# A change to a kernel

A Trainium2 kernel in Tile for eight cores. Each change is traced through the code before it is run; then its result is given, and at the end why.

## The inputs

From the reference program:

~~~python
D_MODEL = 1024
BATCH = 1
SEQ = 1024
DEPTH = 1
ATT_HEADS = 8
HEAD_DIM = 64
ATT_WIDTH = ATT_HEADS * HEAD_DIM
CONV_GROUPS = 8
CONV_WIDTH = D_MODEL - ATT_WIDTH
CONV_K = 3
FFN_CONV_K = 3
D_FF = 2816
Q_BLOCK = 128
RMS_EPS = 1e-6
IN_COLS = 3 * ATT_WIDTH + 3 * CONV_WIDTH + 2 * D_MODEL
IN_SPLITS = (ATT_WIDTH, 2 * ATT_WIDTH, 3 * ATT_WIDTH,
             3 * ATT_WIDTH + CONV_WIDTH, 3 * ATT_WIDTH + 2 * CONV_WIDTH,
             3 * ATT_WIDTH + 3 * CONV_WIDTH, 3 * ATT_WIDTH + 3 * CONV_WIDTH + D_MODEL)
kernel_name = "hybrid_stickbreak_shortconv_convffn"
_drawn_inputs = setup_float32
def setup_float32(seed: int = 0) -> dict:
    key = jax.random.key(0)
    ks = jax.random.split(key, 14)
    f32 = jnp.float32
    def nrm(k, shape, fan_in):
        return jax.random.normal(k, shape, f32) * (fan_in ** -0.5)
    def gain(k):
        return 1.0 + 0.05 * jax.random.normal(k, (DEPTH, D_MODEL), f32)
    return {
        "x": jax.random.normal(ks[0], (BATCH, SEQ, D_MODEL), f32),
        "norm_mix_pre": gain(ks[1]),
        "w_in": nrm(ks[2], (DEPTH, D_MODEL, IN_COLS), D_MODEL),
        "conv_mix_w": nrm(ks[3], (DEPTH, CONV_K, CONV_WIDTH), CONV_K),
        "w_att_branch": nrm(ks[4], (DEPTH, ATT_WIDTH, D_MODEL), ATT_WIDTH),
        "w_conv_branch": nrm(ks[5], (DEPTH, CONV_WIDTH, D_MODEL), CONV_WIDTH),
        "w_out": nrm(ks[6], (DEPTH, D_MODEL, D_MODEL), D_MODEL),
        "norm_mix_post": gain(ks[7]),
        "norm_ffn_pre": gain(ks[8]),
        "w_up": nrm(ks[9], (DEPTH, D_MODEL, 2 * D_FF), D_MODEL),
        "conv_ffn_w": nrm(ks[10], (DEPTH, FFN_CONV_K, 2 * D_FF), FFN_CONV_K),
        "w_down": nrm(ks[11], (DEPTH, D_FF, D_MODEL), D_FF),
        "norm_ffn_post": gain(ks[12]),
    }
def setup_float32(seed=0):
    import zlib
    import numpy as np
    out = dict(_drawn_inputs(seed))
    spreads = {}
    factors = {}
    for name, (base, spread) in spreads.items():
        noise = np.random.default_rng([zlib.crc32(name.encode()), seed]).standard_normal(out[name].shape)
        drawn = base * np.exp(spread * noise) if base else spread * noise
        out[name] = __import__('jax').numpy.asarray(drawn.astype(out[name].dtype))
    for name, factor in factors.items():
        out[name] = (out[name] * factor).astype(out[name].dtype)
    return out
def setup_inputs():
    return {k: jnp.asarray(v).astype(jnp.bfloat16) for k, v in setup_float32(0).items()}
~~~

## The kernel

This version passes the check below.

~~~python
import numpy as np
import concourse.bass as bass
from concourse import mybir
from concourse import masks
from concourse.libnrt import PhysicalAddress, get_dma_mask_from_physical, logical_to_physical_core_id
from concourse.replica_groups import get_hbm_peer
dt = mybir.dt
BF = dt.bfloat16
F32 = dt.float32
AF = mybir.ActivationFunctionType
ALU = mybir.AluOpType
ENG = mybir.EngineType
GROUPS = [list(range(8))]
EPS = 1e-6
NB = 66
def input_shard_spec():
    return {"conv_mix_w": (None, None, ("core_a", "core_b", "hbm")), "w_down": (None, "hbm", None)}
def overlap(ap2d, col0, n, stride, width):
    part = list(ap2d.ap)[0]
    return bass.AP(ap2d.tensor, ap2d.offset + col0, [list(part), [stride, n], [1, width]])
def kernel(tc, ins, outs):
    with tc.manual_schedule(engines={ENG.Pool, ENG.SP}):
        body(tc, ins, outs)
def body(tc, ins, outs):
    nc = tc.nc
    x, w_in, w_up, w_down = ins["x"], ins["w_in"], ins["w_up"], ins["w_down"]
    out = outs[0]
    V, S, T, G = nc.vector, nc.scalar, nc.tensor, nc.gpsimd
    pid = nc.sync.partition_id()
    maskdram = nc.inline_tensor(
        np.array([[0.0] * 2 + [1.0] * 2] + [[1.0] * 4] * 7, dtype=np.float32), name="halo_mask")
    def after(later, earlier):
        tc.add_manual_dep(
            later.ins, earlier.ins.name,
            mybir.DependencyInfo(mybir.DependencyClass.Sync, mybir.DependencyReason.DATA),
            reason="pace the weight stream")
    def behind(later, earlier):
        tc.add_manual_dep(
            later.ins, earlier.ins.name,
            mybir.DependencyInfo(mybir.DependencyClass.NoSync, mybir.DependencyReason.DATA),
            reason="issue order")
        return later
    loads = []
    def wload(o, i, lag=4):
        d = nc.sync.dma_start(out=o, in_=i)
        if len(loads) >= lag:
            after(d, loads[-lag])
        loads.append(d)
        return d
    with tc.sbuf_pool(name="keep", bufs=1) as keep, tc.sbuf_pool(name="big", bufs=1) as big, \
            tc.psum_pool(name="ps", bufs=1) as ps:
        def bank(tag, bufs, dtype=F32, cols=512):
            return ps.tile([128, cols], dtype, tag=tag, bufs=bufs, name=tag)
        mm = lambda dtype=F32, cols=512: bank("mm", 2, dtype, cols)
        cur = [0]
        def at(off, shape, dtype, name):
            n = int(np.prod(shape[1:])) * (4 if dtype == F32 else 2)
            cur[0] = off + (n + 31) // 32 * 32
            return big.tile(shape, dtype, name=name, offset=off)
        nxt = lambda shape, dtype, name: at(cur[0], shape, dtype, name)
        R0, R1, R2 = 0, 16384, 32768
        hall = [[at(R0 + 8192 * h + 4096 * q, [128, 8, 4, 64], BF, f"hall{h}{q}") for q in range(2)] for h in range(2)]
        cur[0] = R1
        wT = [nxt([128, 8, 128], BF, f"wT{i}") for i in range(5)]
        xo = nxt([128, 1024], BF, "xo")
        xn = nxt([128, 1024], BF, "xn")
        hmine = [[nxt([128, 4, 64], BF, f"hmine{h}{q}") for q in range(2)] for h in range(2)]
        cur[0] = R2
        wac = nxt([128, 8, 1024], BF, "wac")
        wo = nxt([128, 8, 1024], BF, "wo")
        wu = [nxt([128, 2, 8, 256 if j < 5 else 128], BF, f"wu{j}") for j in range(6)]
        wd = [nxt([128, 1024], BF, f"wd{j}") for j in range(11)]
        R4 = cur[0]
        qz = nxt([128, 1024], BF, "qz")
        kz = nxt([128, 1024], BF, "kz")
        vcb = nxt([128, 1024], BF, "vcb")
        vtok = nxt([128, 8, 128], BF, "vtok")
        cv = nxt([128, 1024], BF, "cv")
        ut = nxt([128, 1026], BF, "ut")
        es = [nxt([128, 512], F32, f"e{i}") for i in range(3)]
        sps = [nxt([128, 512], BF, f"sp{i}") for i in range(3)]
        ws = [nxt([128, 512], BF, f"w{i}") for i in range(3)]
        tss = [nxt([128, 512], BF, f"ts{i}") for i in range(2)]
        ident = keep.tile([128, 128], BF, name="ident")
        onesm = keep.tile([128, 128], BF, name="onesm")
        onesm4 = keep.tile([128, 128], BF, name="onesm4")
        g_postB = keep.tile([128, 8, NB], BF, name="g_postB")
        g_ffnB = keep.tile([128, 8, NB], BF, name="g_ffnB")
        pairm = keep.tile([128, 128], F32, name="pairm")
        vecs = keep.tile([128, 160], F32, name="vecs")
        epsc = keep.tile([128, 1], F32, name="epsc")
        xT = keep.tile([128, 2, 8, NB], BF, name="xT")
        x1T = keep.tile([128, 2, 8, NB], BF, name="x1T")
        h2 = [keep.tile([128, 2, 8, NB], BF, name=f"h2_{h}") for h in range(2)]
        frecv = [keep.tile([128, 512], BF, name=f"frecv{h}") for h in range(2)]
        x1tok = [keep.tile([128, 512], BF, name=f"x1tok{h}") for h in range(2)]
        g_fpost = keep.tile([128, 512], BF, name="g_fpost")
        oc = keep.tile([128, 1026], BF, name="oc")
        gs = keep.tile([128, 2, 1026], BF, name="gs")
        ocin = [keep.tile([128, 8, NB], BF, name=f"ocin{h}") for h in range(2)]
        gsin = [keep.tile([128, 2, 8, NB], BF, name=f"gsin{h}") for h in range(2)]
        ntri = keep.tile([128, 128], BF, name="ntri")
        nones = keep.tile([128, 128], BF, name="nones")
        m01 = keep.tile([128, 128], BF, name="m01")
        mneg = keep.tile([128, 128], BF, name="mneg")
        s1 = keep.tile([90, 128], BF, name="s1")
        s3 = keep.tile([3, 128], BF, name="s3")
        cmix = keep.tile([128, 3], F32, name="cmix")
        hm4 = keep.tile([4, 1], F32, name="hm4")
        xh = keep.tile([4, 1024], BF, name="xh")
        ssq = keep.tile([128, 2], F32, name="ssq")
        rstd = keep.tile([128, 1], F32, name="rstd")
        s0 = keep.tile([8, 128], BF, name="s0")
        g_pre = keep.tile([128, 8], F32, name="g_pre")
        g_post = vecs[:, 8:16]
        g_ffn = vecs[:, 16:24]
        def cw(i, c):
            o = 24 + 33 * (c // 11) + 11 * i + c % 11
            return vecs[:, o:o + 1]
        apid = S.partition_id()
        nc.sync.dma_start(out=xo[0:64, :], in_=x[0, bass.ds(pid * 64, 64), :])
        S.dma_start(out=xo[64:128, :], in_=x[0, bass.ds(apid * 64 + 512, 64), :])
        S.preload_act_table_set("natural_log_exp_and_others")
        V.memset(s3[:], 0.0)
        V.memset(s1[:], 0.0)
        g8 = lambda nm: ins[nm][0].rearrange("(a b) -> a b", b=128)
        nc.sync.dma_start(out=s0[:], in_=g8("norm_mix_pre"))
        def win(t, half, c0, n):
            src = w_in[0].rearrange("(k p) c -> p k c", p=128)
            return wload(wT[t][:, :, half: half + n], src[:, :, bass.ds(c0, n)], lag=6)
        win(0, 0, pid * 64, 64)
        win(0, 64, pid * 64 + 512, 64)
        win(1, 0, pid * 64 + 1024, 64)
        win(1, 64, pid * 64 + 1536, 64)
        pb = pid % 2
        with tc.collective(replica_groups=GROUPS, shared_outs=[t[:] for hh in hall for t in hh], sems=4, stream="h") as cc:
            masks.make_identity(nc, ident[:])
            V.memset(epsc[:], EPS)
            V.memset(onesm[:], 1.0 / 1024)
            V.memset(onesm4[:], 1.0 / 4096)
            masks.make_lower_triangular(nc, ntri[:], val=-1.0, diag=True)
            G.memset(nones[:], -1.0)
            G.memset(m01[:], 1.0)
            G.affine_select(out=m01[:], in_=m01[:], pattern=[[1, 128]], compare_op=ALU.is_gt,
                            fill=0.0, base=0, channel_multiplier=-1)
            G.memset(mneg[:], 0.0)
            G.affine_select(out=mneg[:], in_=mneg[:], pattern=[[1, 128]], compare_op=ALU.is_gt,
                            fill=-1e30, base=0, channel_multiplier=-1)
            V.memset(oc[:, 0:2], 0.0)
            V.memset(ut[:, 0:2], 0.0)
            V.memset(qz[64:128, :], 0.0)
            V.memset(kz[64:128, :], 0.0)
            V.memset(vtok[:, :, 64:128], 0.0)
            V.memset(gs[:, :, 0:2], 0.0)
            pv0 = bank("av", 2, BF, 1024)
            T.transpose(pv0[:, 0:8], s0[:], ident[0:8, 0:8])
            V.tensor_copy(g_pre[:], pv0[:, 0:8])
            for h in range(2):
                R = slice(64 * h, 64 * h + 64)
                S.activation(xn[R, 0:512], xo[R, 0:512], AF.Square, accum_out=ssq[R, 0:1])
                V.scalar_tensor_tensor(xn[R, 512:1024], xo[R, 512:1024], 1.0, xo[R, 512:1024], op0=ALU.mult, op1=ALU.mult,
                                       accum_out=ssq[R, 1:2])
                V.tensor_tensor(rstd[R], ssq[R, 0:1], ssq[R, 1:2], op=ALU.add)
                S.activation(rstd[R], rstd[R], AF.Ln, bias=epsc[R], scale=1.0 / 1024)
                S.activation(rstd[R], rstd[R], AF.Exp, scale=-0.5)
                V.tensor_scalar(xn[R], xo[R], rstd[R], None, op0=ALU.mult)
                pt = mm(BF, 512)
                for k in range(8):
                    T.transpose(pt[:, k * 64:(k + 1) * 64], xn[R, k * 128:(k + 1) * 128], ident[R, R])
                for q in range(2):
                    hm = V.tensor_tensor(hmine[h][q][:], pt[:, 256 * q:256 * q + 256].rearrange("p (k t) -> p k t", t=64),
                                         g_pre[:, 4 * q:4 * q + 4].unsqueeze(2).to_broadcast([128, 4, 64]), op=ALU.mult)
                    inc = cc.remote_dma_broadcast_einops(
                        hall[h][q][:].rearrange("p r k t -> p r (k t)"), hmine[h][q][:].rearrange("p k t -> p (k t)"),
                        remote_sem=cc.sems[2 * h + q], repeat="R p f -> S p R f")
            for h in range(2):
                for q in range(2):
                    cc.wait_inc(cc.sems[2 * h + q], inc, acquire=[hall[h][q][:]])
        scratch = bank("av", 2)
        for _ in range(10):
            T.matmul(scratch[:, 0:256], hmine[0][0][:, 0:2, :].rearrange("p a b -> p (a b)"),
                     hmine[0][0][:].rearrange("p a b -> p (a b)"), start=True, stop=True)
        def small_vectors():
            pv = mm(BF, 1024)
            T.transpose(pv[:, 0:90], s1[:], ident[0:90, 0:90])
            T.transpose(pv[:, 156:159], s3[:], ident[0:3, 0:3])
            d = V.tensor_copy(vecs[:, 0:90], pv[:, 0:90])
            tc.add_manual_dep(d.ins, hm.ins.name, mybir.DependencyInfo(
                mybir.DependencyClass.NoSync, mybir.DependencyReason.DATA), reason="behind the first norm")
            V.tensor_copy(cmix[:], pv[:, 156:159])
            V.tensor_scalar(g_postB[:], g_post.unsqueeze(2).to_broadcast([128, 8, NB]), 0.5, None, op0=ALU.mult)
            V.tensor_copy(g_ffnB[:], g_ffn.unsqueeze(2).to_broadcast([128, 8, NB]))
        d = win(2, 0, pid * 64 + 2048, 64)
        after(d, hm)
        win(2, 64, pid * 64 + 2560, 64)
        win(3, 0, pid * 128 + 3072, 128)
        win(4, 0, pid * 128 + 4096, 128)
        nc.sync.dma_start(out=xh[0:2, :], in_=x[0, bass.ds((pid * 64 + 1022) % 1024, 2), :])
        nc.sync.dma_start(out=xh[2:4, :], in_=x[0, bass.ds(pid * 64 + 510, 2), :])
        nc.sync.dma_start(out=hm4[:], in_=maskdram[bass.ds(pid, 1), :].rearrange("a b -> b a"))
        nc.sync.dma_start(out=s1[8:16, :], in_=g8("norm_mix_post"))
        nc.sync.dma_start(out=s1[16:24, :], in_=g8("norm_ffn_pre"))
        nc.sync.dma_start(out=s3[:, 64:128], in_=ins["conv_mix_w"][0, :, :])
        cfw = ins["conv_ffn_w"][0].rearrange("i (c b) -> i c b", b=128)
        for part in range(2):
            for i in range(3):
                c0 = 24 + 33 * part + 11 * i
                nc.sync.dma_start(out=s1[c0:c0 + 11, :], in_=cfw[i, bass.ds(pb * 11 + 22 * part, 11), :])
        for r in range(0, 8, 2):
            wload(wac[0:64, r:r + 2, :], ins["w_att_branch"][0].rearrange("(r c) n -> c r n", c=64)[:, r:r + 2, :])
            wload(wac[64:128, r:r + 2, :], ins["w_conv_branch"][0].rearrange("(r c) n -> c r n", c=64)[:, r:r + 2, :])
        for b in range(2):
            wload(g_fpost[64 * b:64 * b + 64, :],
                  ins["norm_ffn_post"][0:1, 512 * b:512 * b + 512].to_broadcast([64, 512]))
        for k in range(8):
            wload(wo[:, k, :], ins["w_out"][0].rearrange("(k p) n -> p k n", p=128)[:, k, :])
        upv = w_up[0].rearrange("(k p) c -> p k c", p=128)
        for j in range(6):
            n = 256 if j < 5 else 128
            for part in range(2):
                for kk in range(0, 8, 4):
                    wload(wu[j][:, part, kk:kk + 4], upv[:, kk:kk + 4, bass.ds(pb * 1408 + 2816 * part + 256 * j, n)])
        for j in range(11):
            wload(wd[j][:], w_down[0, 128 * j:128 * (j + 1), :])
        def proj(t, h):
            p = mm()
            for k in range(8):
                T.matmul(p[:].rearrange("p (r t) -> p r t", t=64), wT[t][:, k, :], hall[h][k // 4][:, :, k % 4, :],
                         start=(k == 0), stop=(k == 7))
            return p
        cnt = {"e": 0, "sp": 0, "w": 0, "ts": 0}
        def rot(lst, key):
            cnt[key] += 1
            return lst[(cnt[key] - 1) % len(lst)]
        gate_ops = []
        def gates(h):
            for gi in range(2):
                p = proj(3 + gi, h)
                g = S.activation(gs[:, gi, 2 + 512 * h: 514 + 512 * h], p[:], AF.Tanh, scale=0.5)
                behind(g, gate_set)
                gate_ops.append(g)
        def exchange_gates(h):
            with tc.collective(replica_groups=GROUPS, shared_outs=[gsin[h][:]], sems=1, stream=f"g{h}") as cc:
                inc = 0
                for gi in range(2):
                    inc += cc.remote_dma_broadcast_einops(
                        gsin[h][:, gi], overlap(gs[:, gi], 512 * h, 8, 64, NB),
                        remote_sem=cc.sems[0], rearrange="R p S f -> S p R f")
                cc.wait_inc(cc.sems[0], inc, acquire=[gsin[h][:]])
        def exchange_heads(h):
            with tc.collective(replica_groups=GROUPS, shared_outs=[ocin[h][:]], sems=1, stream=f"o{h}") as cc:
                inc = cc.remote_dma_broadcast_einops(
                    ocin[h][:], overlap(oc[:], 512 * h, 8, 64, NB),
                    remote_sem=cc.sems[0], rearrange="R p S f -> S p R f")
                cc.wait_inc(cc.sems[0], inc, acquire=[ocin[h][:]])
        L, H = slice(0, 64), slice(64, 128)
        def qkv(h):
            t0 = 512 * h
            c = slice(t0, t0 + 512)
            p = proj(0, h)
            S.mul(qz[L, c], p[L, :], 0.125)
            V.tensor_copy(kz[L, c], p[H, :])
            p = proj(1, h)
            V.tensor_copy(vcb[:, c], p[:])
            pvt = mm(BF, 512)
            for j in range(4):
                T.transpose(pvt[:, j * 64:(j + 1) * 64], vcb[L, t0 + 128 * j: t0 + 128 * (j + 1)], ident[0:64, 0:64])
            V.tensor_copy(vtok[:, 4 * h:4 * h + 4, 0:64], pvt[:, 0:256].rearrange("p (j d) -> p j d", d=64))
        last_exp = [None]
        rs_set, rs_ops, gelus = [], [], []
        def table_set(name, *earlier):
            d = S.preload_act_table_set(name)
            for e in earlier:
                behind(d, e)
            return d
        def attention(h):
            t0 = 512 * h
            top = 4 * h + 3
            av = bank("av", 2)
            prev = None
            for i in range(top, -1, -1):
                c0 = max(0, 128 * (i - 4 * h))
                diag = i >= 4 * h
                n = 512 - c0
                cs = slice(c0, 512)
                ki = kz[:, 128 * i:128 * (i + 1)]
                qi = qz[:, t0 + c0: t0 + 512]
                z = bank("z", 2)
                T.matmul(z[:, cs], ki, qi, start=True, stop=True)
                e = rot(es, "e")
                S.activation(e[:, cs], z[:, cs], AF.Exp)
                S.activation(e[:, cs], e[:, cs], AF.Ln, bias=1.0)
                sp = rot(sps, "sp")
                V.scalar_tensor_tensor(sp[:, cs], e[:, cs], 40.0, z[:, cs], op0=ALU.min, op1=ALU.max)
                if diag:
                    V.tensor_tensor(sp[:, c0:c0 + 128], sp[:, c0:c0 + 128], m01[:], op=ALU.mult)
                P = bank("P", 2)
                T.matmul(P[:, cs], ki, qi, start=True, stop=False)
                if diag:
                    T.matmul(P[:, c0:c0 + 128], ident[:], mneg[:], start=False, stop=False)
                if prev is not None:
                    pc = max(0, 128 * (i + 1 - 4 * h))
                    T.matmul(P[:, pc:512], nones[:], prev[:, pc:512], start=False, stop=False)
                T.matmul(P[:, cs], ntri[:], sp[:, cs], start=False, stop=True)
                w = rot(ws, "w")
                last_exp[0] = S.activation(w[:, cs], P[:, cs], AF.Exp)
                vi = vtok[:, i, :]
                if diag:
                    T.matmul(av[:, c0:c0 + 128], vi, w[:, c0:c0 + 128], start=(i == top), stop=False)
                    if n > 128:
                        T.matmul(av[:, c0 + 128:512], vi, w[:, c0 + 128:512], start=False, stop=(i == 0))
                else:
                    T.matmul(av[:], vi, w[:], start=False, stop=(i == 0))
                if i > 0:
                    if prev is None:
                        prev = sp
                    else:
                        nt = rot(tss, "ts")
                        pc = max(0, 128 * (i + 1 - 4 * h))
                        V.tensor_tensor(nt[:, pc:512], prev[:, pc:512], sp[:, pc:512], op=ALU.add)
                        if pc > c0:
                            V.tensor_copy(nt[:, c0:pc], sp[:, c0:pc])
                        prev = nt
            V.tensor_copy(oc[0:64, 2 + t0:2 + t0 + 512], av[0:64, :])
        def conv(h):
            t0 = 512 * h
            p = proj(2, h)
            c = cv[H, t0:t0 + 512]
            V.tensor_copy(c, p[0:64, :])
            V.tensor_tensor(ut[H, 2 + t0:514 + t0], p[H, :], c, op=ALU.mult)
            V.tensor_scalar(c, ut[H, t0:t0 + 512], cmix[H, 0:1], None, op0=ALU.mult)
            V.scalar_tensor_tensor(c, ut[H, t0 + 1:t0 + 513], cmix[H, 1:2], c, op0=ALU.mult, op1=ALU.add)
            V.scalar_tensor_tensor(c, ut[H, t0 + 2:t0 + 514], cmix[H, 2:3], c, op0=ALU.mult, op1=ALU.add)
            V.tensor_tensor(oc[H, 2 + t0:514 + t0], c, vcb[H, t0:t0 + 512], op=ALU.mult)
        def residual():
            behind(V.tensor_scalar(xh[:], xh[:], hm4[:], None, op0=ALU.mult), last_exp[0])
            pr = mm(BF, 1024)
            for k in range(8):
                T.transpose(pr[:, k * 128:(k + 1) * 128], xo[:, k * 128:(k + 1) * 128], ident[:])
            V.tensor_copy(xT[:, :, :, 2:NB], pr[:].rearrange("p (k h t) -> p h k t", h=2, t=64))
            pr2 = mm(BF, 1024)
            for k in range(8):
                T.transpose(pr2[:, k * 4:(k + 1) * 4], xh[:, k * 128:(k + 1) * 128], ident[0:4, 0:4])
            V.tensor_copy(xT[:, :, :, 0:2], pr2[:, 0:32].rearrange("p (k h t) -> p h k t", h=2, t=2))
        def newton_rsqrt(ms, n):
            v, y, t = [keep.tile([128, NB], F32, name=f"rs{i}", tag=f"rs{i}", bufs=1)[:, 0:n] for i in range(3)]
            V.tensor_scalar(v, ms, EPS, None, op0=ALU.add)
            V.tensor_scalar(y.bitcast(dt.int32), v.bitcast(dt.int32), -0.5, 1597463007.0, op0=ALU.mult, op1=ALU.add)
            for _ in range(3):
                V.scalar_tensor_tensor(t, v, -0.5, y, op0=ALU.mult, op1=ALU.mult)
                V.tensor_tensor(t, t, y, op=ALU.mult)
                V.scalar_tensor_tensor(y, t, 1.5, y, op0=ALU.add, op1=ALU.mult)
            return y
        def rsqrt(ms, n, scale=1.0):
            r = keep.tile([128, NB], F32, name="r", tag="r", bufs=4)[:, 0:n]
            behind(S.activation(r, ms, AF.Ln, bias=epsc[:], scale=scale), rs_set[-1])
            rs_ops.append(S.activation(r, r, AF.Exp, scale=-0.5))
            return r
        def mid(h):
            mg = keep.tile([128, 8, NB], BF, name=f"mg{h}")
            for b in range(2):
                ya, yc = bank("z", 2), bank("P", 2)
                for c in range(4):
                    ct = 4 * b + c
                    for r in range(8):
                        T.matmul(ya[:, c * NB:(c + 1) * NB], wac[0:64, r, ct * 128:(ct + 1) * 128], ocin[h][0:64, r, :],
                                 start=(r == 0), stop=(r == 7))
                        T.matmul(yc[:, c * NB:(c + 1) * NB], wac[64:128, r, ct * 128:(ct + 1) * 128], ocin[h][64:128, r, :],
                                 start=(r == 0), stop=(r == 7))
                v3 = lambda p: p[:, 0:4 * NB].rearrange("p (c t) -> p c t", t=NB)
                t1 = keep.tile([128, 4, NB], BF, name="t1", tag="t1", bufs=2)
                t2 = keep.tile([128, 4, NB], BF, name="t2", tag="t2", bufs=2)
                for gi, (t, y) in enumerate(((t1, ya), (t2, yc))):
                    V.scalar_tensor_tensor(t[:], gsin[h][:, gi, 4 * b:4 * b + 4, :], 1.0, v3(y), op0=ALU.add, op1=ALU.mult)
                V.tensor_tensor(mg[:, 4 * b:4 * b + 4, :], t1[:], t2[:], op=ALU.add)
            ms = bank("av", 2)
            m2 = [bank("z", 2), bank("P", 2)]
            for kb in range(2):
                for b in range(2):
                    for c in range(4):
                        ct = 4 * b + c
                        for k in range(4 * kb, 4 * kb + 4):
                            T.matmul(m2[b][:, c * NB:(c + 1) * NB], wo[:, k, ct * 128:(ct + 1) * 128], mg[:, k, :],
                                     start=(k == 0 and c == 0), stop=(k == 7 and c == 3))
            m2g = keep.tile([128, 8, NB], F32, name="m2g", tag="m2g", bufs=1)
            for b in range(2):
                sq = keep.tile([128, 4 * NB], BF, name="sq", tag="sq", bufs=2)
                S.activation(sq[:], m2[b][:, 0:4 * NB], AF.Square)
                V.tensor_tensor(m2g[:, 4 * b:4 * b + 4, :], m2[b][:, 0:4 * NB].rearrange("p (c t) -> p c t", t=NB),
                                g_postB[:, 4 * b:4 * b + 4, :], op=ALU.mult)
                for c in range(4):
                    T.matmul(ms[:, 0:NB], onesm4[:], sq[:, c * NB:(c + 1) * NB],
                             start=(b == 0 and c == 0), stop=(b == 1 and c == 3))
            r1 = rsqrt(ms[:, 0:NB], NB)
            ms2 = bank("av", 2)
            x1h = x1T[:, h]
            for b in range(2):
                a = keep.tile([128, 4, NB], BF, name="aa", tag="aa", bufs=2)
                cs = slice(4 * b, 4 * b + 4)
                V.tensor_tensor(a[:], m2g[:, cs, :], r1.unsqueeze(1).to_broadcast([128, 4, NB]), op=ALU.mult)
                V.tensor_tensor(x1h[:, cs, :], a[:], xT[:, h, cs, :], op=ALU.add)
                sq = keep.tile([128, 4, NB], BF, name="sq", tag="sq", bufs=2)
                S.activation(sq[:], x1h[:, cs, :], AF.Square)
                for c in range(4):
                    T.matmul(ms2[:, 0:NB], onesm[:], sq[:, c, :],
                             start=(b == 0 and c == 0), stop=(b == 1 and c == 3))
            r2 = rsqrt(ms2[:, 0:NB], NB)
            hg = keep.tile([128, 8, NB], BF, name="hg", tag="hg", bufs=1)
            V.tensor_tensor(hg[:], x1h, g_ffnB[:], op=ALU.mult)
            V.tensor_tensor(h2[h][:, 0], hg[:], r2.unsqueeze(1).to_broadcast([128, 8, NB]), op=ALU.mult)
        def to_pair(dst, src, name):
            with tc.collective(replica_groups=GROUPS, shared_outs=[dst], sems=1, stream=name) as cc:
                for arm in tc.SwitchCoreId([ENG.Pool], n=128):
                    peer = get_hbm_peer(arm.pa)
                    cc.remote_dma(dst, src, remote_sem=cc.sems[0], pid=peer.peer_pid,
                                  routing_id=peer.peer_routing_id, dma_engine_mask=peer.peer_dma_mask)
                cc.wait_inc(cc.sems[0], 16, acquire=[dst], expected_ns=1500)
        qkv(0)
        attention(0)
        qkv(1)
        small_vectors()
        attention(1)
        gate_set = table_set("exp_and_others", last_exp[0])
        conv(0)
        exchange_heads(0)
        conv(1)
        gates(0)
        exchange_gates(0)
        exchange_heads(1)
        gates(1)
        exchange_gates(1)
        rs_set.append(table_set("natural_log_exp_and_others", *gate_ops))
        V.tensor_tensor(pairm[:, 0:64], ident[:, 0:64], ident[:, 64:128], op=ALU.add)
        V.tensor_scalar(pairm[:, 64:128], pairm[:, 0:64], 1.0 / 1024, None, op0=ALU.mult)
        V.tensor_copy(pairm[:, 0:64], pairm[:, 64:128])
        residual()
        mid(0)
        to_pair(h2[0][:, 1], h2[0][:, 0], "h2a")
        mid(1)
        to_pair(h2[1][:, 1], h2[1][:, 0], "h2b")
        gelu_set = table_set("gelu_apprx_tanh_and_others", *rs_ops)
        cur[0] = R4
        pT = [nxt([128, 11, 2, 64], BF, f"pT{h}") for h in range(2)]
        t0s = [nxt([128, 2, 64], F32, f"t0_{i}") for i in range(22)]
        gls = [nxt([128, 2, 64], BF, f"gl{i}") for i in range(4)]
        yos = [nxt([128, 512], BF, f"yo{h}") for h in range(2)]
        yts = [nxt([128, 512], F32, f"yt{h}") for h in range(2)]
        fsend = [nxt([128, 512], BF, f"fsend{h}") for h in range(2)]
        fj = nxt([128, 512], BF, "fj")
        yall = [at(R0 + 8192 * h, [128, 8, 512], BF, f"yall{h}") for h in range(2)]
        for h in range(2):
            G.memset(yall[h][:], 0.0)
        tags = [("mm", 2), ("z", 2), ("P", 2)]
        c2 = {"u": 0, "t": 0, "g": 0}
        def up(j, h):
            tag, bufs = tags[c2["u"] % 3]
            c2["u"] += 1
            p = bank(tag, bufs)
            ts = []
            for part in (1, 0):
                u = p[:, part * 2 * NB: (part + 1) * 2 * NB].rearrange("p (s t) -> p s t", t=NB)
                for k in range(8):
                    T.matmul(u, wu[j // 2][:, part, k, (j % 2) * 128:(j % 2) * 128 + 128],
                             h2[h][:, :, k, :], start=(k == 0), stop=(k == 7))
            for part in (1, 0):
                ct = 11 * part + j
                u = p[:, part * 2 * NB: (part + 1) * 2 * NB].rearrange("p (s t) -> p s t", t=NB)
                t0 = t0s[c2["t"] % 22][:]
                c2["t"] += 1
                S.activation(t0, u[:, :, 0:64], AF.Copy, scale=cw(0, ct))
                V.scalar_tensor_tensor(t0, u[:, :, 1:65], cw(1, ct), t0, op0=ALU.mult, op1=ALU.add)
                V.scalar_tensor_tensor(t0, u[:, :, 2:66], cw(2, ct), t0, op0=ALU.mult, op1=ALU.add)
                ts.append(t0)
            gl = gls[c2["g"] % 4][:]
            c2["g"] += 1
            gelus.append(behind(S.activation(gl, ts[0], AF.Gelu_apprx_tanh), gelu_set))
            V.tensor_tensor(pT[h][:, j], gl, ts[1], op=ALU.mult)
        def tokens(h):
            px = mm(BF, 512)
            for k in range(8):
                b = k // 4
                T.transpose(px[64 * b:64 * b + 64, 128 * (k % 4):128 * (k % 4) + 128], x1T[:, h, k, 2:NB], ident[:])
            V.tensor_copy(x1tok[h][:], px[:])
        def down(h):
            fp, f = bank("av", 2), bank("av", 2)
            for slot, acc in ((1, fp), (0, f)):
                for j in range(11):
                    for b in range(2):
                        if slot == 0 and j == 9 and b == 0:
                            T.matmul(f[:], ident[:], frecv[h][:], start=False, stop=False)
                        T.matmul(acc[64 * b:64 * b + 64, :], pT[h][:, j, slot], wd[j][:, 512 * b:512 * (b + 1)],
                                 start=(j == 0), stop=(j == 10))
                if slot == 1:
                    S.copy(fsend[h][:, 0:256], fp[:, 0:256])
                    V.tensor_copy(fsend[h][:, 256:512], fp[:, 256:512])
                    to_pair(frecv[h][:], fsend[h][:], f"f{h}")
            fs = keep.tile([128, 1], F32, name=f"fs{h}")
            S.activation(fj[:], f[:], AF.Square, accum_out=fs[:])
            V.tensor_tensor(yts[h][:], f[:], g_fpost[:], op=ALU.mult)
            pm = mm()
            T.matmul(pm[:, 0:1], pairm[:], fs[:], start=True, stop=True)
            fr = rsqrt(pm[:, 0:1], 1) if h == 1 else newton_rsqrt(pm[:, 0:1], 1)
            V.scalar_tensor_tensor(yos[h][:], yts[h][:], fr, x1tok[h][:], op0=ALU.mult, op1=ALU.add)
        def send(h):
            with tc.collective(replica_groups=GROUPS, shared_outs=[yall[h][:]], sems=1, stream=f"y{h}") as cc:
                for arm in tc.SwitchCoreId([ENG.Pool], n=128):
                    r = arm.logical % 8
                    dst = logical_to_physical_core_id(arm.logical - r, arm.node_id_4)
                    pa = PhysicalAddress.from_phys(dst, node_id=arm.node_id_4)
                    cc.remote_dma(yall[h][:, r, :], yos[h][:], remote_sem=cc.sems[0], pid=pa.pnc, routing_id=pa.rid,
                                  dma_engine_mask=get_dma_mask_from_physical(int(arm), dst))
                    if r == 0:
                        base = arm.logical
                        n = sum(get_dma_mask_from_physical(
                            logical_to_physical_core_id(base + q, arm.node_id_4), dst).bit_count() for q in range(8))
                        cc.wait_inc(cc.sems[0], n, acquire=[yall[h][:]], expected_ns=1500)
            for b in range(2):
                o = out[0, 512 * h:512 * (h + 1), 512 * b:512 * (b + 1)].rearrange("(r t) c -> t r c", t=64)
                nc.sync.dma_start(out=o, in_=yall[h][64 * b:64 * b + 64, :, :])
        for h in range(2):
            for j in range(11):
                up(j, h)
            if h == 1:
                rs_set.append(table_set("natural_log_exp_and_others", *gelus[-2:]))
            tokens(h)
            down(h)
            send(h)
~~~

## The check

Each version is built for the chip and then run in the instruction-level simulator with its race detector on. The run must end, and the outputs must be finite and agree with the reference within bounds. A version can fail by a data race, a semaphore race, a deadlock, NaN or inf, wrong values, a read of memory that it has not written, or a refusal by the build. The simulator fills memory that was never written with NaN and refuses most reads of bytes that still belong to an earlier tile. Tile gives a tile its slot at its first write; tiles of one tag take their slots in the order in which the code first writes them, while other ready work may be reordered; a deadlock over slots is found when the kernel is built.

## Change 1, to the kernel above

~~~diff
--- before.py
+++ after.py
@@ -13,6 +13,7 @@
 GROUPS = [list(range(8))]
 EPS = 1e-6
 NB = 66
+NT0 = 18
 def input_shard_spec():
     return {"conv_mix_w": (None, None, ("core_a", "core_b", "hbm")), "w_down": (None, "hbm", None)}
 def overlap(ap2d, col0, n, stride, width):
@@ -51,7 +52,7 @@
             tc.psum_pool(name="ps", bufs=1) as ps:
         def bank(tag, bufs, dtype=F32, cols=512):
             return ps.tile([128, cols], dtype, tag=tag, bufs=bufs, name=tag)
-        mm = lambda dtype=F32, cols=512: bank("mm", 2, dtype, cols)
+        mm = lambda dtype=F32, cols=512: bank("mm", 1, dtype, cols)
         cur = [0]
         def at(off, shape, dtype, name):
             n = int(np.prod(shape[1:])) * (4 if dtype == F32 else 2)
@@ -61,8 +62,10 @@
         R0, R1, R2 = 0, 16384, 32768
         hall = [[at(R0 + 8192 * h + 4096 * q, [128, 8, 4, 64], BF, f"hall{h}{q}") for q in range(2)] for h in range(2)]
         cur[0] = R1
-        wT = [nxt([128, 8, 128], BF, f"wT{i}") for i in range(5)]
+        wT = [nxt([128, 8, 128], BF, f"wT{i}") for i in range(3)]
         xo = nxt([128, 1024], BF, "xo")
+        R1b = cur[0]
+        wT += [nxt([128, 8, 128], BF, f"wT{i}") for i in range(3, 5)]
         xn = nxt([128, 1024], BF, "xn")
         hmine = [[nxt([128, 4, 64], BF, f"hmine{h}{q}") for q in range(2)] for h in range(2)]
         cur[0] = R2
@@ -81,6 +84,8 @@
         sps = [nxt([128, 512], BF, f"sp{i}") for i in range(3)]
         ws = [nxt([128, 512], BF, f"w{i}") for i in range(3)]
         tss = [nxt([128, 512], BF, f"ts{i}") for i in range(2)]
+        R5 = cur[0]
+        xh = at(R1b + 4096, [4, 1024], BF, "xh")
         ident = keep.tile([128, 128], BF, name="ident")
         onesm = keep.tile([128, 128], BF, name="onesm")
         onesm4 = keep.tile([128, 128], BF, name="onesm4")
@@ -107,7 +112,6 @@
         s3 = keep.tile([3, 128], BF, name="s3")
         cmix = keep.tile([128, 3], F32, name="cmix")
         hm4 = keep.tile([4, 1], F32, name="hm4")
-        xh = keep.tile([4, 1024], BF, name="xh")
         ssq = keep.tile([128, 2], F32, name="ssq")
         rstd = keep.tile([128, 1], F32, name="rstd")
         s0 = keep.tile([8, 128], BF, name="s0")
@@ -128,10 +132,8 @@
         def win(t, half, c0, n):
             src = w_in[0].rearrange("(k p) c -> p k c", p=128)
             return wload(wT[t][:, :, half: half + n], src[:, :, bass.ds(c0, n)], lag=6)
-        win(0, 0, pid * 64, 64)
-        win(0, 64, pid * 64 + 512, 64)
-        win(1, 0, pid * 64 + 1024, 64)
-        win(1, 64, pid * 64 + 1536, 64)
+        win(3, 0, pid * 128 + 3072, 128)
+        win(4, 0, pid * 128 + 4096, 128)
         pb = pid % 2
         with tc.collective(replica_groups=GROUPS, shared_outs=[t[:] for hh in hall for t in hh], sems=4, stream="h") as cc:
             masks.make_identity(nc, ident[:])
@@ -152,7 +154,7 @@
             V.memset(kz[64:128, :], 0.0)
             V.memset(vtok[:, :, 64:128], 0.0)
             V.memset(gs[:, :, 0:2], 0.0)
-            pv0 = bank("av", 2, BF, 1024)
+            pv0 = bank("av", 1, BF, 1024)
             T.transpose(pv0[:, 0:8], s0[:], ident[0:8, 0:8])
             V.tensor_copy(g_pre[:], pv0[:, 0:8])
             for h in range(2):
@@ -162,7 +164,7 @@
                                        accum_out=ssq[R, 1:2])
                 V.tensor_tensor(rstd[R], ssq[R, 0:1], ssq[R, 1:2], op=ALU.add)
                 S.activation(rstd[R], rstd[R], AF.Ln, bias=epsc[R], scale=1.0 / 1024)
-                S.activation(rstd[R], rstd[R], AF.Exp, scale=-0.5)
+                norm_exp = S.activation(rstd[R], rstd[R], AF.Exp, scale=-0.5)
                 V.tensor_scalar(xn[R], xo[R], rstd[R], None, op0=ALU.mult)
                 pt = mm(BF, 512)
                 for k in range(8):
@@ -176,7 +178,7 @@
             for h in range(2):
                 for q in range(2):
                     cc.wait_inc(cc.sems[2 * h + q], inc, acquire=[hall[h][q][:]])
-        scratch = bank("av", 2)
+        scratch = bank("av", 1)
         for _ in range(10):
             T.matmul(scratch[:, 0:256], hmine[0][0][:, 0:2, :].rearrange("p a b -> p (a b)"),
                      hmine[0][0][:].rearrange("p a b -> p (a b)"), start=True, stop=True)
@@ -190,22 +192,26 @@
             V.tensor_copy(cmix[:], pv[:, 156:159])
             V.tensor_scalar(g_postB[:], g_post.unsqueeze(2).to_broadcast([128, 8, NB]), 0.5, None, op0=ALU.mult)
             V.tensor_copy(g_ffnB[:], g_ffn.unsqueeze(2).to_broadcast([128, 8, NB]))
-        d = win(2, 0, pid * 64 + 2048, 64)
+        d = win(1, 0, pid * 64 + 1024, 64)
         after(d, hm)
+        win(1, 64, pid * 64 + 1536, 64)
+        win(0, 0, pid * 64, 64)
+        win(0, 64, pid * 64 + 512, 64)
+        win(2, 0, pid * 64 + 2048, 64)
         win(2, 64, pid * 64 + 2560, 64)
-        win(3, 0, pid * 128 + 3072, 128)
-        win(4, 0, pid * 128 + 4096, 128)
-        nc.sync.dma_start(out=xh[0:2, :], in_=x[0, bass.ds((pid * 64 + 1022) % 1024, 2), :])
-        nc.sync.dma_start(out=xh[2:4, :], in_=x[0, bass.ds(pid * 64 + 510, 2), :])
-        nc.sync.dma_start(out=hm4[:], in_=maskdram[bass.ds(pid, 1), :].rearrange("a b -> b a"))
-        nc.sync.dma_start(out=s1[8:16, :], in_=g8("norm_mix_post"))
-        nc.sync.dma_start(out=s1[16:24, :], in_=g8("norm_ffn_pre"))
-        nc.sync.dma_start(out=s3[:, 64:128], in_=ins["conv_mix_w"][0, :, :])
+        gpid = G.partition_id()
+        G.dma_start(out=xh[0:2, :], in_=x[0, bass.ds((gpid * 64 + 1022) % 1024, 2), :])
+        G.dma_start(out=xh[2:4, :], in_=x[0, bass.ds(gpid * 64 + 510, 2), :])
+        G.dma_start(out=hm4[:], in_=maskdram[bass.ds(gpid, 1), :].rearrange("a b -> b a"))
+        G.dma_start(out=s1[8:16, :], in_=g8("norm_mix_post"))
+        G.dma_start(out=s1[16:24, :], in_=g8("norm_ffn_pre"))
+        G.dma_start(out=s3[:, 64:128], in_=ins["conv_mix_w"][0, :, :])
         cfw = ins["conv_ffn_w"][0].rearrange("i (c b) -> i c b", b=128)
+        gpb = gpid % 2
         for part in range(2):
             for i in range(3):
                 c0 = 24 + 33 * part + 11 * i
-                nc.sync.dma_start(out=s1[c0:c0 + 11, :], in_=cfw[i, bass.ds(pb * 11 + 22 * part, 11), :])
+                G.dma_start(out=s1[c0:c0 + 11, :], in_=cfw[i, bass.ds(gpb * 11 + 22 * part, 11), :])
         for r in range(0, 8, 2):
             wload(wac[0:64, r:r + 2, :], ins["w_att_branch"][0].rearrange("(r c) n -> c r n", c=64)[:, r:r + 2, :])
             wload(wac[64:128, r:r + 2, :], ins["w_conv_branch"][0].rearrange("(r c) n -> c r n", c=64)[:, r:r + 2, :])
@@ -222,8 +228,14 @@
                     wload(wu[j][:, part, kk:kk + 4], upv[:, kk:kk + 4, bass.ds(pb * 1408 + 2816 * part + 256 * j, n)])
         for j in range(11):
             wload(wd[j][:], w_down[0, 128 * j:128 * (j + 1), :])
+        early = ["m", "m", "mm"]
         def proj(t, h):
-            p = mm()
+            if early:
+                tag = early[0]
+                early.append(early.pop(0))
+                p = bank(tag, 2 if tag == "m" else 1)
+            else:
+                p = mm()
             for k in range(8):
                 T.matmul(p[:].rearrange("p (r t) -> p r t", t=64), wT[t][:, k, :], hall[h][k // 4][:, :, k % 4, :],
                          start=(k == 0), stop=(k == 7))
@@ -232,12 +244,12 @@
         def rot(lst, key):
             cnt[key] += 1
             return lst[(cnt[key] - 1) % len(lst)]
-        gate_ops = []
+        gate_ops, gate_set = [], []
         def gates(h):
             for gi in range(2):
                 p = proj(3 + gi, h)
                 g = S.activation(gs[:, gi, 2 + 512 * h: 514 + 512 * h], p[:], AF.Tanh, scale=0.5)
-                behind(g, gate_set)
+                behind(g, gate_set[0])
                 gate_ops.append(g)
         def exchange_gates(h):
             with tc.collective(replica_groups=GROUPS, shared_outs=[gsin[h][:]], sems=1, stream=f"g{h}") as cc:
@@ -266,7 +278,7 @@
             for j in range(4):
                 T.transpose(pvt[:, j * 64:(j + 1) * 64], vcb[L, t0 + 128 * j: t0 + 128 * (j + 1)], ident[0:64, 0:64])
             V.tensor_copy(vtok[:, 4 * h:4 * h + 4, 0:64], pvt[:, 0:256].rearrange("p (j d) -> p j d", d=64))
-        last_exp = [None]
+        last_exp, att_set = [None], []
         rs_set, rs_ops, gelus = [], [], []
         def table_set(name, *earlier):
             d = S.preload_act_table_set(name)
@@ -276,7 +288,7 @@
         def attention(h):
             t0 = 512 * h
             top = 4 * h + 3
-            av = bank("av", 2)
+            av = bank("av", 1)
             prev = None
             for i in range(top, -1, -1):
                 c0 = max(0, 128 * (i - 4 * h))
@@ -288,7 +300,7 @@
                 z = bank("z", 2)
                 T.matmul(z[:, cs], ki, qi, start=True, stop=True)
                 e = rot(es, "e")
-                S.activation(e[:, cs], z[:, cs], AF.Exp)
+                behind(S.activation(e[:, cs], z[:, cs], AF.Exp), att_set[0])
                 S.activation(e[:, cs], e[:, cs], AF.Ln, bias=1.0)
                 sp = rot(sps, "sp")
                 V.scalar_tensor_tensor(sp[:, cs], e[:, cs], 40.0, z[:, cs], op0=ALU.min, op1=ALU.max)
@@ -359,7 +371,7 @@
         def mid(h):
             mg = keep.tile([128, 8, NB], BF, name=f"mg{h}")
             for b in range(2):
-                ya, yc = bank("z", 2), bank("P", 2)
+                ya, yc = bank("m", 2), bank("m", 2)
                 for c in range(4):
                     ct = 4 * b + c
                     for r in range(8):
@@ -373,8 +385,8 @@
                 for gi, (t, y) in enumerate(((t1, ya), (t2, yc))):
                     V.scalar_tensor_tensor(t[:], gsin[h][:, gi, 4 * b:4 * b + 4, :], 1.0, v3(y), op0=ALU.add, op1=ALU.mult)
                 V.tensor_tensor(mg[:, 4 * b:4 * b + 4, :], t1[:], t2[:], op=ALU.add)
-            ms = bank("av", 2)
-            m2 = [bank("z", 2), bank("P", 2)]
+            m2 = [bank("m", 2), bank("m", 2)]
+            ms, ms2 = [m[:, 5 * NB:6 * NB] for m in m2]
             for kb in range(2):
                 for b in range(2):
                     for c in range(4):
@@ -389,10 +401,9 @@
                 V.tensor_tensor(m2g[:, 4 * b:4 * b + 4, :], m2[b][:, 0:4 * NB].rearrange("p (c t) -> p c t", t=NB),
                                 g_postB[:, 4 * b:4 * b + 4, :], op=ALU.mult)
                 for c in range(4):
-                    T.matmul(ms[:, 0:NB], onesm4[:], sq[:, c * NB:(c + 1) * NB],
+                    T.matmul(ms, onesm4[:], sq[:, c * NB:(c + 1) * NB],
                              start=(b == 0 and c == 0), stop=(b == 1 and c == 3))
-            r1 = rsqrt(ms[:, 0:NB], NB)
-            ms2 = bank("av", 2)
+            r1 = rsqrt(ms, NB)
             x1h = x1T[:, h]
             for b in range(2):
                 a = keep.tile([128, 4, NB], BF, name="aa", tag="aa", bufs=2)
@@ -402,9 +413,9 @@
                 sq = keep.tile([128, 4, NB], BF, name="sq", tag="sq", bufs=2)
                 S.activation(sq[:], x1h[:, cs, :], AF.Square)
                 for c in range(4):
-                    T.matmul(ms2[:, 0:NB], onesm[:], sq[:, c, :],
+                    T.matmul(ms2, onesm[:], sq[:, c, :],
                              start=(b == 0 and c == 0), stop=(b == 1 and c == 3))
-            r2 = rsqrt(ms2[:, 0:NB], NB)
+            r2 = rsqrt(ms2, NB)
             hg = keep.tile([128, 8, NB], BF, name="hg", tag="hg", bufs=1)
             V.tensor_tensor(hg[:], x1h, g_ffnB[:], op=ALU.mult)
             V.tensor_tensor(h2[h][:, 0], hg[:], r2.unsqueeze(1).to_broadcast([128, 8, NB]), op=ALU.mult)
@@ -415,45 +426,50 @@
                     cc.remote_dma(dst, src, remote_sem=cc.sems[0], pid=peer.peer_pid,
                                   routing_id=peer.peer_routing_id, dma_engine_mask=peer.peer_dma_mask)
                 cc.wait_inc(cc.sems[0], 16, acquire=[dst], expected_ns=1500)
+        gate_set.append(table_set("exp_and_others", norm_exp))
+        gates(0)
+        gates(1)
+        att_set.append(table_set("natural_log_exp_and_others", *gate_ops))
+        rs_set.append(att_set[0])
         qkv(0)
+        exchange_gates(0)
+        exchange_gates(1)
         attention(0)
+        small_vectors()
+        conv(0)
         qkv(1)
-        small_vectors()
-        attention(1)
-        gate_set = table_set("exp_and_others", last_exp[0])
-        conv(0)
         exchange_heads(0)
-        conv(1)
-        gates(0)
-        exchange_gates(0)
-        exchange_heads(1)
-        gates(1)
-        exchange_gates(1)
-        rs_set.append(table_set("natural_log_exp_and_others", *gate_ops))
-        V.tensor_tensor(pairm[:, 0:64], ident[:, 0:64], ident[:, 64:128], op=ALU.add)
+        behind(V.tensor_tensor(pairm[:, 0:64], ident[:, 0:64], ident[:, 64:128], op=ALU.add), last_exp[0])
         V.tensor_scalar(pairm[:, 64:128], pairm[:, 0:64], 1.0 / 1024, None, op0=ALU.mult)
         V.tensor_copy(pairm[:, 0:64], pairm[:, 64:128])
         residual()
+        early.clear()
         mid(0)
         to_pair(h2[0][:, 1], h2[0][:, 0], "h2a")
+        attention(1)
+        conv(1)
+        exchange_heads(1)
+        yall = [[at(R0 + 8192 * h + 4096 * g, [128, 4, 512], BF, f"yall{h}{g}") for g in range(2)] for h in range(2)]
+        for h in range(2):
+            for g in range(2):
+                G.memset(yall[h][g][:], 0.0)
         mid(1)
         to_pair(h2[1][:, 1], h2[1][:, 0], "h2b")
-        gelu_set = table_set("gelu_apprx_tanh_and_others", *rs_ops)
+        gelu_set = table_set("gelu_apprx_tanh_and_others", last_exp[0], *rs_ops)
+        cur[0] = R1b
+        pT = [nxt([128, 11, 2, 64], BF, f"pT{h}") for h in range(2)]
+        gls = [nxt([128, 2, 64], BF, f"gl{i}") for i in range(4)]
+        fj = nxt([128, 512], BF, "fj")
         cur[0] = R4
-        pT = [nxt([128, 11, 2, 64], BF, f"pT{h}") for h in range(2)]
-        t0s = [nxt([128, 2, 64], F32, f"t0_{i}") for i in range(22)]
-        gls = [nxt([128, 2, 64], BF, f"gl{i}") for i in range(4)]
         yos = [nxt([128, 512], BF, f"yo{h}") for h in range(2)]
         yts = [nxt([128, 512], F32, f"yt{h}") for h in range(2)]
         fsend = [nxt([128, 512], BF, f"fsend{h}") for h in range(2)]
-        fj = nxt([128, 512], BF, "fj")
-        yall = [at(R0 + 8192 * h, [128, 8, 512], BF, f"yall{h}") for h in range(2)]
-        for h in range(2):
-            G.memset(yall[h][:], 0.0)
-        tags = [("mm", 2), ("z", 2), ("P", 2)]
+        cur[0] = R5
+        t0s = [nxt([128, 2, 64], F32, f"t0_{i}") for i in range(NT0)]
+        tags = [("mm", 1), ("z", 2), ("P", 2), ("av", 1), ("z", 2), ("P", 2)]
         c2 = {"u": 0, "t": 0, "g": 0}
         def up(j, h):
-            tag, bufs = tags[c2["u"] % 3]
+            tag, bufs = tags[c2["u"] % 6]
             c2["u"] += 1
             p = bank(tag, bufs)
             ts = []
@@ -465,7 +481,7 @@
             for part in (1, 0):
                 ct = 11 * part + j
                 u = p[:, part * 2 * NB: (part + 1) * 2 * NB].rearrange("p (s t) -> p s t", t=NB)
-                t0 = t0s[c2["t"] % 22][:]
+                t0 = t0s[c2["t"] % NT0][:]
                 c2["t"] += 1
                 S.activation(t0, u[:, :, 0:64], AF.Copy, scale=cw(0, ct))
                 V.scalar_tensor_tensor(t0, u[:, :, 1:65], cw(1, ct), t0, op0=ALU.mult, op1=ALU.add)
@@ -482,46 +498,56 @@
                 T.transpose(px[64 * b:64 * b + 64, 128 * (k % 4):128 * (k % 4) + 128], x1T[:, h, k, 2:NB], ident[:])
             V.tensor_copy(x1tok[h][:], px[:])
         def down(h):
-            fp, f = bank("av", 2), bank("av", 2)
+            fp, f = bank("m", 2), bank("m", 2)
             for slot, acc in ((1, fp), (0, f)):
                 for j in range(11):
                     for b in range(2):
-                        if slot == 0 and j == 9 and b == 0:
-                            T.matmul(f[:], ident[:], frecv[h][:], start=False, stop=False)
                         T.matmul(acc[64 * b:64 * b + 64, :], pT[h][:, j, slot], wd[j][:, 512 * b:512 * (b + 1)],
-                                 start=(j == 0), stop=(j == 10))
+                                 start=(j == 0), stop=(j == 10 and slot == 1))
                 if slot == 1:
                     S.copy(fsend[h][:, 0:256], fp[:, 0:256])
                     V.tensor_copy(fsend[h][:, 256:512], fp[:, 256:512])
                     to_pair(frecv[h][:], fsend[h][:], f"f{h}")
-            fs = keep.tile([128, 1], F32, name=f"fs{h}")
-            S.activation(fj[:], f[:], AF.Square, accum_out=fs[:])
+            T.matmul(f[:], ident[:], frecv[h][:], start=False, stop=True)
+            fs = keep.tile([128, 2], F32, name=f"fs{h}")
+            S.activation(fj[:, 0:256], f[:, 0:256], AF.Square, accum_out=fs[:, 0:1])
             V.tensor_tensor(yts[h][:], f[:], g_fpost[:], op=ALU.mult)
+            S.activation(fj[:, 256:512], f[:, 256:512], AF.Square, accum_out=fs[:, 1:2])
             pm = mm()
-            T.matmul(pm[:, 0:1], pairm[:], fs[:], start=True, stop=True)
+            for i in range(2):
+                T.matmul(pm[:, 0:1], pairm[:], fs[:, i:i + 1], start=(i == 0), stop=(i == 1))
             fr = rsqrt(pm[:, 0:1], 1) if h == 1 else newton_rsqrt(pm[:, 0:1], 1)
             V.scalar_tensor_tensor(yos[h][:], yts[h][:], fr, x1tok[h][:], op0=ALU.mult, op1=ALU.add)
         def send(h):
-            with tc.collective(replica_groups=GROUPS, shared_outs=[yall[h][:]], sems=1, stream=f"y{h}") as cc:
+            with tc.collective(replica_groups=GROUPS, shared_outs=[yall[h][0][:], yall[h][1][:]], sems=2,
+                               stream=f"y{h}") as cc:
                 for arm in tc.SwitchCoreId([ENG.Pool], n=128):
                     r = arm.logical % 8
                     dst = logical_to_physical_core_id(arm.logical - r, arm.node_id_4)
                     pa = PhysicalAddress.from_phys(dst, node_id=arm.node_id_4)
-                    cc.remote_dma(yall[h][:, r, :], yos[h][:], remote_sem=cc.sems[0], pid=pa.pnc, routing_id=pa.rid,
-                                  dma_engine_mask=get_dma_mask_from_physical(int(arm), dst))
+                    cc.remote_dma(yall[h][r // 4][:, r % 4, :], yos[h][:], remote_sem=cc.sems[r // 4], pid=pa.pnc,
+                                  routing_id=pa.rid, dma_engine_mask=get_dma_mask_from_physical(int(arm), dst))
                     if r == 0:
-                        base = arm.logical
-                        n = sum(get_dma_mask_from_physical(
-                            logical_to_physical_core_id(base + q, arm.node_id_4), dst).bit_count() for q in range(8))
-                        cc.wait_inc(cc.sems[0], n, acquire=[yall[h][:]], expected_ns=1500)
-            for b in range(2):
-                o = out[0, 512 * h:512 * (h + 1), 512 * b:512 * (b + 1)].rearrange("(r t) c -> t r c", t=64)
-                nc.sync.dma_start(out=o, in_=yall[h][64 * b:64 * b + 64, :, :])
-        for h in range(2):
-            for j in range(11):
-                up(j, h)
-            if h == 1:
-                rs_set.append(table_set("natural_log_exp_and_others", *gelus[-2:]))
-            tokens(h)
-            down(h)
-            send(h)
+                        for g in range(2):
+                            n = sum(get_dma_mask_from_physical(
+                                logical_to_physical_core_id(arm.logical + 4 * g + q, arm.node_id_4), dst).bit_count()
+                                for q in range(4))
+                            cc.wait_inc(cc.sems[g], n, acquire=[yall[h][g][:]], expected_ns=1500)
+            for g in range(2):
+                for b in range(2):
+                    o = out[0, 512 * h + 256 * g:512 * h + 256 * g + 256, 512 * b:512 * (b + 1)].rearrange(
+                        "(r t) c -> t r c", t=64)
+                    nc.sync.dma_start(out=o, in_=yall[h][g][64 * b:64 * b + 64, :, :])
+        for j in range(11):
+            up(j, 0)
+        for j in range(6):
+            up(j, 1)
+        tokens(0)
+        down(0)
+        send(0)
+        for j in range(6, 11):
+            up(j, 1)
+        rs_set.append(table_set("natural_log_exp_and_others", *gelus))
+        tokens(1)
+        down(1)
+        send(1)
~~~

### Trace

1. Hunks in order.
   - `NT0 = 18`; `mm` goes to one buffer.
   - `wT3`, `wT4` move behind `xo`; `R1b` and `R5` are new. `xh` moves from `keep` to offset `R1b + 4096`.
   - Gate weights load first. Ten small DMAs move to the Pool queue.
   - `av` goes to one buffer; a new tag `m` has two. `proj` rotates m, m, mm.
   - Table preloads are reordered. `ms`, `ms2` become columns of `m2`.
   - Gates run before attention, and `mid(0)` before `attention(1)`.
   - `yall` splits into four tiles. `pT`, `gls`, `fj`, `t0s`, `yos` are relocated.
   - `down` adds `frecv` last and uses two sum columns. `send` uses two semaphores. `up` for h=1 is split 6 and 5.

2. Low SBUF. `wT0..2` take 16384 to 22528 and `xo` ends at 24576 = R1b. `wT3,4` end at 28672, `xn` at 30720, `hmine` at 32768. `xh` takes 28672 to 30720, exactly `xn`. Can its DMA land while `xn` is needed? The first write, `G.dma_start(out=xh[0:2, :]...`, is traced after both norm loops, so it waits for the accessors of `xn`, the transposes. The early `tile()` call takes no slot. The writes are all traced after the last use of `xn`.

3. Late overlays. `pT` is 2 x 2816 and ends at 30208, `gls` ends at 31232, `fj` at 32256. They cover `wT3,4`, `xn`/`xh` and parts of `hmine`. The last users are `gates(1)`, `residual()` and the scratch matmuls, all traced earlier. `yos`+`yts`+`fsend` = 2048+4096+2048 = 8192 from R4, covering `qz`, `kz`, `vcb`, `vtok`, all finished in `attention(1)`/`conv(1)`. `yall[h][g]` covers `hall[h][g]` byte for byte, and its memset is traced after `conv(1)`, the last `proj`.

4. Space in bytes.
   - R4 = 32768 + 16384 + 16384 + 40960 + 4096 + 22528 = 133120.
   - R5 = R4 + 8192 + 2048 + 2080 + 6144 + 3072 + 3072 + 2048 = 159776. `t0s` adds 18 x 512 = 9216, so `big` ends at 168992.
   - `keep`, up to `g_pre` without `xh`: 768 + 2112 + 512 + 640 + 32 + 2112 + 2112 + 4224 + 2048 + 2048 + 1024 + 2080 + 4128 + 2112 + 4224 + 1024 + 512 + 64 + 64 + 256 + 32 = 32128.
   - Rotating ones: rs 864, r 1152, mg 2112, t1/t2 2176, m2g 2112, sq 1088, aa 1088, hg 1056, fs 64 = 11712. `keep` is 43840.
   - Total 212832 against about 208 KiB, which leaves next to nothing. It fits by the printed tiles; a hidden constant of the builder cannot be seen. One more `t0s` tile would overflow.

5. PSUM: mm 1, av 1, z 2, P 2, m 2 = 8 banks. Is any old buffer count left? `pv0`, `scratch` and `attention` say 1 for `av`; `mid` and `down` use m with 2; the `tags` list says mm 1, av 1. Eight banks of 2 KiB are exactly filled.

6. `proj` rotation: gates(0) m, m; gates(1) mm, m; qkv(0) m, mm; conv(0) m; qkv(1) m, mm. In `qkv`, `p` in mm is followed by `pvt` in mm with one buffer. Is there a cycle? The transposes read `vcb`, which the last reader of `p` writes, so `p` is free by then. After `early.clear()`, `conv(1)` uses mm. `residual` copies out `pr` before `pr2` needs the bank. No holder waits for its successor.

7. `mid` on two m banks: ya, yc; ya, yc; then m2[0], m2[1]. Each pair is consumed into t1/t2 first. `ms` is m2[0] columns 330 to 396, clear of 0 to 264. Its `start=True` clears the bits of the whole bank, per the Trainium skill's PSUM page, but not data. Could m2[0] still be accumulating? `sq` for b=0 reads the finished sum and feeds that matmul. The `m2g` read of m2[0] is traced before it, and same-bank pairs on two engines are serialized. For b=1 `ms` continues in m2[0] with no start between. `ms2` starts in m2[1] only after `r1`, hence after both `sq` and `m2g` of m2[1]. No open group loses its bits.

8. Activation tables. `gate_set` stands behind `norm_exp` of h=1. Could the Ln/Exp of h=0 slip behind it? They are traced earlier with little but `xo` to wait for; the order is not pinned, and the builder's handling of a late one is not shown. Tanh sits in `exp_and_others`. `att_set` stands behind all four gates, and every attention Exp behind `att_set`, with Ln following by data. `rs_set[0]` is the same set. `gelu_set` stands behind `last_exp[0]` of attention(1) and four `rs_ops`. The final set stands behind all 22 gelus; h=0 uses the VectorE Newton form.

9. Small inputs. The G loads name the same rows with `gpid`, and `gpb` is `gpid % 2`. No cast is involved. `small_vectors()` is traced after them and before `conv(0)`, the first reader of `cmix`; `vecs` and `g_postB` are also ready before `mid`. The SP list is now win 3, 4, 1, 1, 0, 0, 2, 2, and each `wT` is written before its `proj`.

10. Pool runs in program order: h, small DMAs, g0, g1, o0, h2a, o1, four memsets, h2b, f0, y0, f1, y1. Does any wait need a later entry? o0 needs attention(0), conv(0); h2a needs mid(0), which needs g0 and o0. o1 needs attention(1) and conv(1), neither of which reads a Pool product later than the small DMAs. The memsets need conv(1). h2b needs mid(1), thus g1 and o1. Every core has the same order. g0 reads gs columns 0 to 513 and g1 512 to 1025, all written or zeroed.

11. `up` banks: calls 0 to 16 run before `tokens(0)`. mm then goes px, pm, and call 18. pm needs f0 only, not `up(6,1)`. `t0s` call 18 reuses tile 0 of u=0, whose readers are traced earlier. `pT[1]` is complete before `down(1)`.

12. `down`: f opens with j=0 on partitions 0 to 63 and 64 to 127, which are different quadrants, so each start leaves the other alone. Without the old middle add, `T.matmul(f[:], ident[:], frecv[h][:], start=False, stop=True)` finds all bits set and adds once. Peer progress: slot 1 and `fsend` need no `frecv`. The Square halves 0:256 and 256:512 give fs columns 0 and 1, and pm adds both with start at i=0. The mean is unchanged.

13. `send`: r=0 goes to yall[0] slot 0 on sems[0], r=3 to slot 3 of it, r=4 to yall[1] slot 0 on sems[1], r=7 to slot 3. The waits sum masks for `4 * g + q`, so q 0..3 or 4..7, matching the writers of each semaphore. Output rows start at 512h + 256g with r of 4 by 64; r=5, h=1 lands at 768 + 64 = 832 = 512 + 320, as before. Neither semaphore mixes groups.

14. Weighing. No race, lost accumulation bit or cycle was found. The riskiest new access is the `ms` matmul inside m2[0], closed by its dependence on `sq` and the earlier `m2g` read. What remains is the thin SBUF margin (a build refusal if something unseen is allocated) and the unpinned h=0 norm activations. The forecast is a pass.

Verdict before the run: it passes the check (chance of passing: 79 in 100).

### Result

The version passed the check.

## Why change 1 passed

A near version read memory that it had not written, or went out of bounds:

~~~text
concourse.bass_interp.WorkerFailure: Worker process crashed during simulation: 1 (exit code 1), 2 (exit code 1), 3 (exit code 1), 4 (exit code 1), 5 (exit code 1), 6 (exit code 1), 7 (exit code 1), 8 (exit code 1)
Worker 1 raised RuntimeError: Attempt to read data for sbuf tensor cmix_188 (id: 87) accessed memory that's uninitialized
(The other workers' errors are in this exception's `raised`, and on stderr.)
~~~

From that version to this one:

~~~diff
--- before.py
+++ after.py
@@ -436,8 +436,8 @@
         exchange_gates(1)
         attention(0)
+        small_vectors()
         conv(0)
         qkv(1)
         exchange_heads(0)
-        small_vectors()
         behind(V.tensor_tensor(pairm[:, 0:64], ident[:, 0:64], ident[:, 64:128], op=ALU.add), last_exp[0])
         V.tensor_scalar(pairm[:, 64:128], pairm[:, 0:64], 1.0 / 1024, None, op0=ALU.mult)
~~~

The easiest place to break was the first read of `cmix`. In the program before the change, `small_vectors()` stood before both `conv` calls. The change moves `conv(0)` ahead of `qkv(1)`, and `conv(0)` reads `cmix[H, 0:1]`, `cmix[H, 1:2]` and `cmix[H, 2:3]`. The only writer is `V.tensor_copy(cmix[:], pv[:, 156:159])` inside `small_vectors()`. Tile builds a dependence on a write only when the write is traced before the read, so the call order in the Python text decides.

In this version `small_vectors()` comes right after `attention(0)` and before `conv(0)`, so the write precedes the reads. The near version called it after `exchange_heads(0)`. Its `conv(0)` then read the tile with no earlier write, and the message names that tile: "sbuf tensor cmix_188 ... uninitialized". The two programs differ only in where that call stands.

The helper's other results, `g_postB`, `g_ffnB` and `vecs`, are first read outside it in `mid(0)` or later, behind both positions. The inputs `s1` and `s3` are filled by the `G.dma_start` lines, traced before the call. The rule comes from the code's order and the message.

On a chip. No chip run of this version is shown, and a pass in the simulator leaves that open.

The trace in hindsight. The forecast was right. Step 9 decided it: it places `small_vectors()` "before `conv(0)`, the first reader of `cmix`". Step 2 stands: the writes of `xh` are traced after the last use of `xn`, the transposes. Step 10's "Every core has the same order" holds. Step 4 recounts: `big` ends at 168992, and the listed `keep` sizes add to 43840. Step 1 is false in its count: twelve small DMAs move to the Pool queue, six single ones and six in the `conv_ffn_w` loops, not ten. Step 3 names the scratch matmuls as the last users of `hmine`, but they read only `hmine[0][0]`; the other `hmine` tiles that `fj` covers were last read by their broadcasts, which are also traced earlier. Step 7 is wrong to derive the `m2g` read of m2[1] from `r1`, which does not depend on that read; that read is ordered before `ms2` by the same-bank rule, and a start clears bits, not data. Step 8 leaned on unseen builder handling of the unpinned h=0 `Ln` and `Exp`, which the pass does not show; the pass does settle the unseen space constant in step 4.

To carry over. When a change moves a consumer such as `conv(0)` earlier in a Tile program, find the helper that first writes each tile it reads, here `small_vectors()` for `cmix`, and check that the call still stands before it.
